# A change to a kernel

A Trainium2 kernel in Tile. Each change is traced through the code before it is run; then its result is given, and at the end why.

## The inputs

From the reference program:

~~~python
D_MODEL = 1024
BATCH = 1
SEQ = 512
DEPTH = 1
CHUNK = 128
MLP_GROUPS = 8
MLP_GROUP_DIM = 128
MLP_WIDTH = MLP_GROUPS * MLP_GROUP_DIM
WINDOW = 128
N_Q_HEADS = 16
N_KV_HEADS = 2
HEAD_DIM = 64
Q_PER_KV = N_Q_HEADS // N_KV_HEADS
ATTN_WIDTH = N_Q_HEADS * HEAD_DIM
KV_WIDTH = N_KV_HEADS * HEAD_DIM
N_BRANCHES = 2
SPLITS = (2 * MLP_WIDTH,
          2 * MLP_WIDTH + ATTN_WIDTH,
          2 * MLP_WIDTH + ATTN_WIDTH + KV_WIDTH,
          2 * MLP_WIDTH + ATTN_WIDTH + 2 * KV_WIDTH)
IN_COLS = 2 * MLP_WIDTH + ATTN_WIDTH + 2 * KV_WIDTH + N_BRANCHES * D_MODEL
PEER_HEADS = 8
PEER_NKEYS = 128
PEER_EXPERTS = PEER_NKEYS * PEER_NKEYS
PEER_TOPK = 16
PEER_QDIM = 256
PEER_HALF = PEER_QDIM // 2
PEER_BLOCK = 128
ALPHA = (2.0 * DEPTH) ** 0.25
BETA = (8.0 * DEPTH) ** -0.25
LN_EPS = 1e-5
N_MOD = 6
kernel_name = 'hybrid_gmlp_swa_peer_block'
_drawn_inputs = setup_inputs
def setup_inputs(seed: int = 0) -> dict:
    key = jax.random.key(seed)
    ks = jax.random.split(key, 24)
    nrm = lambda k, shape, s: jax.random.normal(k, shape, jnp.float32) * s
    L, D = DEPTH, D_MODEL
    return {
        'x': nrm(ks[0], (BATCH, SEQ, D), 1.0),
        'c': nrm(ks[1], (BATCH, D), 1.0),
        'w_ada': nrm(ks[2], (L, D, N_MOD * D), 0.1 * D ** -0.5),
        'b_ada': nrm(ks[3], (L, N_MOD * D), 0.02),
        'w_in': nrm(ks[4], (L, D, IN_COLS), D ** -0.5),
        'lnv_g': 1.0 + nrm(ks[5], (L, MLP_WIDTH), 0.02),
        'lnv_b': nrm(ks[6], (L, MLP_WIDTH), 0.02),
        'w_spatial': nrm(ks[7], (L, MLP_GROUPS, CHUNK, CHUNK), CHUNK ** -0.5),
        'b_spatial': 1.0 + nrm(ks[8], (L, MLP_GROUPS, CHUNK), 0.1),
        'attn_sinks': nrm(ks[9], (L, N_Q_HEADS), 0.5),
        'w_proj_a': nrm(ks[10], (L, MLP_WIDTH, D), BETA * MLP_WIDTH ** -0.5),
        'w_proj_b': nrm(ks[11], (L, ATTN_WIDTH, D), BETA * ATTN_WIDTH ** -0.5),
        'w_out': nrm(ks[12], (L, D, D), BETA * D ** -0.5),
        'ln1_g': 1.0 + nrm(ks[13], (L, D), 0.02),
        'ln1_b': nrm(ks[14], (L, D), 0.02),
        'w_pq': nrm(ks[15], (L, D, PEER_HEADS * PEER_QDIM), D ** -0.5),
        'sub_keys1': nrm(ks[16], (L, PEER_HEADS, PEER_NKEYS, PEER_HALF), PEER_HALF ** -0.5),
        'sub_keys2': nrm(ks[17], (L, PEER_HEADS, PEER_NKEYS, PEER_HALF), PEER_HALF ** -0.5),
        'peer_u': nrm(ks[18], (L, PEER_EXPERTS, D), D ** -0.5),
        'peer_v': nrm(ks[19], (L, PEER_EXPERTS, D), BETA * PEER_HEADS ** -0.5),
        'ln2_g': 1.0 + nrm(ks[20], (L, D), 0.02),
        'ln2_b': nrm(ks[21], (L, D), 0.02),
    }
def setup_inputs(seed=0):
    import zlib
    import numpy as np
    out = dict(_drawn_inputs(seed))
    spreads = {}
    factors = {'b_ada': 3.206,
     'lnv_g': 33.676,
     'lnv_b': 32.658,
     'b_spatial': 4.131,
     'attn_sinks': 152.515,
     'ln2_g': 25.683,
     'ln2_b': 23.953,
     'w_proj_b': 3.41}
    for name, (base, spread) in spreads.items():
        noise = np.random.default_rng([zlib.crc32(name.encode()), seed]).standard_normal(out[name].shape)
        drawn = base * np.exp(spread * noise) if base else spread * noise
        out[name] = __import__('jax').numpy.asarray(drawn.astype(out[name].dtype))
    for name, factor in factors.items():
        out[name] = (out[name] * factor).astype(out[name].dtype)
    return out
~~~

## The kernel

This version passes the check below.

~~~python
from contextlib import ExitStack
import concourse.bass as bass
import concourse.tile as tile
from concourse import mybir
from concourse._compat import with_exitstack
from concourse.masks import make_identity
F32 = mybir.dt.float32
F32R = mybir.dt.float32r
F16 = mybir.dt.float16
I32 = mybir.dt.int32
U32 = mybir.dt.uint32
AF = mybir.ActivationFunctionType
ALU = mybir.AluOpType
AX = mybir.AxisListType
P = 128
D = 1024
S = 512
NK = D // P
NT = S // P
ALPHA = 2.0 ** 0.25
EPS = 1e-5
NEG = -3.4028234663852886e38
DENSE = 3
SD = DENSE * P
TG = 16
NTAIL = 4
UPUMP = 2.7
GUV = 2.9
GU = 0
NPRE = 2
PLO = 2
QPUMP = 5.5
GPUMP = 5
VDLY = 2
NRES = 21
GR = 1.1
NACT = 4
NEV = 8
EXPD = 3
class Split:
    def __init__(self, hi, lo):
        self.hi, self.lo = hi, lo
    def __getitem__(self, idx):
        return Split(self.hi[idx], self.lo[idx])
@with_exitstack
def block_kernel(ctx, tc, I, out):
    nc = tc.nc
    PS = bass.MemoryType.PSUM
    def mm3(ps, pairs):
        n = len(pairs)
        for i, (l, r) in enumerate(pairs):
            nc.tensor.matmul(ps, l.hi, r.hi, start=(i == 0), stop=False)
            nc.tensor.matmul(ps, l.hi, r.lo, start=False, stop=False)
            last = nc.tensor.matmul(ps, l.lo, r.hi, start=False, stop=(i == n - 1))
        return last
    const = ctx.enter_context(tc.tile_pool(name="const", bufs=1, reuse_waits="tile"))
    ident = const.tile([P, P], F32, name="ident")
    make_identity(nc, ident)
    ones = const.tile([P, P], F32, name="ones")
    nc.gpsimd.memset(ones, 1.0)
    eps = const.tile([P, 1], F32, name="eps")
    nc.gpsimd.memset(eps, EPS)
    mod = const.tile([P, 48], F32, name="mod")
    badac = const.tile([P, 48], F32, name="badac")
    nc.scalar.dma_start(badac, I["b_ada"])
    ln1c = const.tile([P, 2, NK], F32, name="ln1c")
    nc.scalar.dma_start(ln1c, I["ln1c"])
    G2c = const.tile([P, NK], F32, name="G2c")
    B2c = const.tile([P, NK], F32, name="B2c")
    dram = ctx.enter_context(tc.tile_pool(name="dram", bufs=1, space=bass.MemoryType.DRAM))
    NCH = P
    Gpad = dram.tile([SD // TG, P * NCH * TG + 1024], F32, name="Gd")
    Gd = Gpad[:, 0:P * NCH * TG].rearrange("g (p i t) -> g p i t", p=P, i=NCH)
    Ad = dram.tile([NCH, P, SD], F32, name="Ad")
    rowsD = dram.tile([4, D], F32, name="rowsD")
    keep = ctx.enter_context(tc.tile_pool(name="keep", bufs=1, reuse_waits="tile"))
    def big(pool, tag, nm, dt=F32R):
        return pool.tile([P, NK, S], dt, name=nm, tag=tag, bufs=1)
    def ln_stats(pool, src, nm):
        st = pool.tile([P, 2, 6], F32, name=f"st{nm}", tag="lnst", bufs=2)
        for hh in range(2):
            nc.vector.bn_stats(st[:, hh, :], src[:, hh * 512:(hh + 1) * 512])
        mv = pool.tile([P, 2], F32, name=f"mv{nm}", tag="lnmv", bufs=2)
        nc.vector.bn_aggr(mv, st)
        rs = pool.tile([P, 1], F32, name=f"rs{nm}", tag="lnrs", bufs=2)
        nc.scalar.activation(rs, mv[:, 1:2], AF.Sqrt, bias=eps)
        nc.vector.reciprocal(rs, rs)
        return mv, rs
    def ln_apply(pool, dst, src, nm):
        mv, rs = ln_stats(pool, src, nm)
        nc.vector.tensor_scalar(dst, src, mv[:, 0:1], rs, op0=ALU.subtract, op1=ALU.mult)
    with ExitStack() as fr:
        fp = fr.enter_context(tc.tile_pool(name="fp", bufs=1, reuse_waits="tile"))
        wp = fr.enter_context(tc.tile_pool(name="wp", bufs=1, reuse_waits="tile"))
        def load_split(src, nm):
            raw = wp.tile([P, NK * P], F32, name=f"raw{nm}", tag="raw", bufs=4)
            nc.sync.dma_start(raw, src)
            hi = wp.tile([P, NK, P], F32R, name=f"whi{nm}", tag="whi", bufs=2)
            lo = wp.tile([P, NK, P], F32R, name=f"wlo{nm}", tag="wlo", bufs=2)
            hf = hi.rearrange("p k c -> p (k c)")
            nc.scalar.activation(hf, raw, AF.Copy)
            nc.vector.tensor_sub(lo.rearrange("p k c -> p (k c)"), raw, hf.bitcast(F32))
            return Split(hi, lo)
        def load_split_wide(src, nm, tags):
            w = Split(big(fp, tags[0], f"wwhi{nm}"), big(fp, tags[1], f"wwlo{nm}"))
            for j in range(4):
                raw = wp.tile([P, 2, 512], F32, name=f"raww{nm}_{j}", tag="raw", bufs=4)
                nc.sync.dma_start(raw, src[:, 2 * j:2 * j + 2, :])
                js = slice(2 * j, 2 * j + 2)
                nc.scalar.activation(w.hi[:, js, :], raw, AF.Copy)
                nc.vector.tensor_sub(w.lo[:, js, :], raw, w.hi[:, js, :].bitcast(F32))
            return w
        cs = wp.tile([P, D], F32, name="cs")
        crow = wp.tile([1, D], F32, name="crow", tag="raw", bufs=4)
        nc.sync.dma_start(crow, I["c"].unsqueeze(0))
        pmm = fr.enter_context(tc.tile_pool(name="pmm", bufs=1, space=PS, reuse_waits="tile"))
        psc = pmm.tile([P, D], F32, name="psc", tag="ss", bufs=1)
        for hh in range(2):
            nc.tensor.matmul(psc[:, hh * 512:(hh + 1) * 512], ones[0:1, :], crow[:, hh * 512:(hh + 1) * 512],
                             start=True, stop=True)
        nc.scalar.activation(cs, psc, AF.Silu)
        def mod_chunk(j):
            wa = wp.tile([P, D], F32, name=f"wa{j}", tag="raw", bufs=4)
            nc.sync.dma_start(wa, I["w_ada"][j])
            nc.vector.scalar_tensor_tensor(wa, wa, 1.0, cs, op0=ALU.mult, op1=ALU.mult,
                                           accum_out=mod[:, j:j + 1])
        hT = Split(big(keep, "A", "hThi"), big(keep, "B", "hTlo"))
        def bank(tag, bufs, nm):
            return pmm.tile([P, 512], F32, name=nm, tag=tag, bufs=bufs)
        def proj_T(w, act, nm):
            ps = bank("mm", 3, nm)
            mm3(ps, [(w[:, k, :], act[:, k, :]) for k in range(NK)])
            return ps
        wf4 = Split(big(fp, "C", "w4hi"), big(fp, "D", "w4lo"))
        xt = big(fp, "F", "xt", F32)
        raw4 = fp.tile([P, 4, NK, P], F32, name="raw4", tag="G", bufs=1)
        early = []
        def early_w(i, src):
            raw = raw4[:, i]
            nc.sync.dma_start(raw, src.rearrange("p (k c) -> p k c", k=NK))
            w = wf4[:, :, i * P:(i + 1) * P]
            nc.scalar.activation(w.hi, raw, AF.Copy)
            nc.gpsimd.tensor_sub(w.lo, raw, w.hi.bitcast(F32))
            early.append((w, bank("mm", 3, f"pse{i}") if i < 3 else bank("tr", 2, f"pse{i}")))
        def early_w2(j, tag):
            early.append((load_split(I["w_q"][j], f"q{j}"), bank(*tag, f"psq{j}")))
        first = [I["w_k"], I["w_v"], I["w_q"][0], I["w_q"][1]]
        for k in range(NK):
            mod_chunk(k)
            mod_chunk(8 + k)
            if k % 2 == 0:
                nc.sync.dma_start(xt[:, k:k + 2, :], I["xT"][:, k:k + 2, :])
            if k < 4:
                early_w(k, first[k])
            elif k < 6:
                early_w2(k - 2, ("tr", 2) if k == 4 else ("po", 1))
            nc.vector.tensor_add(mod[:, k:k + 1], mod[:, k:k + 1], badac[:, k:k + 1])
            nc.vector.tensor_scalar(mod[:, 8 + k:9 + k], mod[:, 8 + k:9 + k], badac[:, 8 + k:9 + k], 1.0,
                                    op0=ALU.add, op1=ALU.add)
            ht = wp.tile([P, S], F32, name=f"ht{k}", tag="ht", bufs=2)
            nc.scalar.activation(ht, xt[:, k, :], AF.Identity, scale=mod[:, 8 + k:9 + k], bias=mod[:, k:k + 1])
            nc.scalar.activation(hT.hi[:, k, :], ht, AF.Copy)
            nc.vector.tensor_sub(hT.lo[:, k, :], ht, hT.hi[:, k, :].bitcast(F32))
        for k in range(NK):
            for w, ps in early:
                nc.tensor.matmul(ps, w.hi[:, k, :], hT.hi[:, k, :], start=(k == 0), stop=False)
                nc.tensor.matmul(ps, w.hi[:, k, :], hT.lo[:, k, :], start=False, stop=False)
                nc.tensor.matmul(ps, w.lo[:, k, :], hT.hi[:, k, :], start=False, stop=(k == NK - 1))
        att = ExitStack()
        ap_ = att.enter_context(tc.tile_pool(name="att", bufs=1, reuse_waits="tile"))
        kd = [ap_.tile([P, S], F32, name=f"kd{i}") for i in range(2)]
        ps = early[0][1]
        nc.scalar.copy(kd[0][0:64, :], ps[0:64, :])
        nc.scalar.copy(kd[1][64:128, :], ps[64:128, :])
        nc.gpsimd.dma_start(kd[0][64:128, :], kd[0][0:64, :])
        nc.gpsimd.dma_start(kd[1][0:64, :], kd[1][64:128, :])
        vT = ap_.tile([P, S], F32, name="vT", tag="pc", bufs=2)
        nc.scalar.copy(vT, early[1][1])
        qT = big(keep, "E", "qT", F32)
        for j in range(NK):
            ps = early[2 + j][1] if j < 4 else proj_T(load_split(I["w_q"][j], f"q{j}"), hT, f"psq{j}")
            nc.scalar.activation(qT[:, j, :], ps, AF.Copy, scale=0.125)
        vn = ap_.tile([P, NT, P], F32, name="vn")
        ps = bank("tr", 2, "psvn")
        for t in range(NT):
            nc.tensor.transpose(ps[:, t * P:(t + 1) * P], vT[:, t * P:(t + 1) * P], ident)
        nc.scalar.copy(vn.rearrange("p t c -> p (t c)"), ps)
        mcur = ap_.tile([P, P], F32, name="mcur")
        nc.gpsimd.affine_select(mcur, ones, pattern=[[-1, P]], compare_op=ALU.is_ge, fill=0.0, base=0,
                                channel_multiplier=1)
        mcurT = ap_.tile([P, P], F32, name="mcurT")
        nc.gpsimd.affine_select(mcurT, ones, pattern=[[1, P]], compare_op=ALU.is_ge, fill=0.0, base=0,
                                channel_multiplier=-1)
        mcur_i = ap_.tile([P, 4, P], I32, name="mcur_i")
        for j in range(4):
            nc.vector.tensor_copy(mcur_i[:, j, :], mcur)
        sink = ap_.tile([P, 16], F32, name="sink")
        nc.scalar.dma_start(sink, I["sinks"].partition_broadcast(P))
        oT = Split(big(fp, "C", "oThi"), big(fp, "D", "oTlo"))
        def attn_group(n, gh):
            nm = f"{n}_{gh}"
            kv = gh // 2
            sm = ap_.tile([P, 4, P], F32, name=f"sm{nm}", tag="sm", bufs=2)
            pss = pmm.tile([P, 4, 256], F32, name=f"pss{nm}", tag="ss", bufs=1)
            for i in range(4):
                h = 4 * gh + 2 * (i % 2) + i // 2
                r0 = 64 * (h % 2)
                lq = qT[r0:r0 + 64, h // 2, n * P:(n + 1) * P]
                if n > 0:
                    nc.tensor.matmul(pss[:, i, :], lq, kd[kv][r0:r0 + 64, (n - 1) * P:(n + 1) * P],
                                     start=True, stop=True)
                else:
                    nc.tensor.matmul(pss[:, i, P:], lq, kd[kv][r0:r0 + 64, 0:P], start=True, stop=True)
            if n > 0:
                nc.scalar.copy(sm, pss[:, :, 0:P])
            else:
                nc.gpsimd.memset(sm, NEG)
            nc.vector.copy_predicated(sm, mcur_i, pss[:, :, P:])
            st = ap_.tile([P, 4, 4], F32, name=f"ast{nm}", tag="ast", bufs=2)
            m, nm_, z, es = (st[:, i, :] for i in range(4))
            sk = sink[:, 4 * gh:4 * gh + 4]
            nc.vector.tensor_reduce(m, sm, AX.X, ALU.max)
            nc.vector.tensor_max(m, m, sk)
            nc.vector.tensor_scalar(nm_, m, -1.0, None, op0=ALU.mult)
            nc.vector.tensor_sub(es, sk, m)
            nc.scalar.activation(es, es, AF.Exp)
            for i in range(4):
                nc.scalar.activation(sm[:, i, :], sm[:, i, :], AF.Exp, bias=nm_[:, i:i + 1],
                                     accum_out=z[:, i:i + 1])
            nc.vector.tensor_add(z, z, es)
            nc.vector.reciprocal(z, z)
            nc.vector.tensor_mul(sm, sm, z.unsqueeze(2).to_broadcast([P, 4, P]))
            pt = bank("tr", 2, f"pt{nm}")
            for i in range(4):
                nc.tensor.transpose(pt[:, i * P:(i + 1) * P], sm[:, i, :], ident)
            ptv = pt.rearrange("p (h q) -> p h q", h=4)
            pc = ap_.tile([P, 4, P], F32, name=f"pc{nm}", tag="pc", bufs=2)
            nc.vector.tensor_mul(pc, ptv, mcurT.unsqueeze(1).to_broadcast([P, 4, P]))
            po = bank("po", 1, f"po{nm}")
            vs = slice(kv * 64, kv * 64 + 64)
            if n > 0:
                pp = ap_.tile([P, 4, P], F32, name=f"pp{nm}", tag="pp", bufs=2)
                nc.vector.tensor_sub(pp, ptv, pc)
            for par in range(2):
                o = po[par * 64:par * 64 + 64, 0:256].rearrange("p (a q) -> p a q", a=2)
                nc.tensor.matmul(o, vn[:, n, vs], pc[:, 2 * par:2 * par + 2, :], start=True, stop=(n == 0))
                if n > 0:
                    nc.tensor.matmul(o, vn[:, n - 1, vs], pp[:, 2 * par:2 * par + 2, :], start=False, stop=True)
            pv = po[:, 0:256].rearrange("p (a q) -> p a q", a=2)
            dst = (slice(None), slice(2 * gh, 2 * gh + 2), slice(n * P, (n + 1) * P))
            nc.scalar.copy(oT.hi[dst], pv)
            nc.vector.tensor_sub(oT.lo[dst], pv, oT.hi[dst].bitcast(F32))
        vln = fp.tile([P, NT, D], F32, name="vln", tag="F", bufs=1)
        w = None
        for n in range(NT):
            for gh in range(4):
                attn_group(n, gh)
                u = 4 * n + gh
                if u % 8 == 0:
                    w = load_split_wide(I["w_gv"][u // 8], f"gv{u // 8}", ("G", "H"))
                if u % 2 == 1:
                    t = (u % 8) // 2
                    ps = bank("mm", 3, f"psgv{u}")
                    mm3(ps, [(hT[:, k, t * P:(t + 1) * P], w[:, k, :]) for k in range(NK)])
                    nc.scalar.activation(vln[:, t, (u // 8) * 512:(u // 8) * 512 + 512], ps, AF.Gelu)
        att.close()
        sp_ = ExitStack()
        sp = sp_.enter_context(tc.tile_pool(name="sp", bufs=1, reuse_waits="tile"))
        lnv = sp.tile([P, 2, D], F32, name="lnv")
        nc.sync.dma_start(lnv, I["lnv"].partition_broadcast(P))
        bsr = sp.tile([P, 8, P], F32, name="bsr")
        nc.sync.dma_start(bsr, I["b_sp"].partition_broadcast(P))
        wst = sp.tile([P, 8, P], F32, name="wst")
        nc.sync.dma_start(wst, I["w_sp"])
        nc.gpsimd.affine_select(wst, wst, pattern=[[0, 8], [1, P]], compare_op=ALU.is_ge, fill=0.0, base=0,
                                channel_multiplier=-1)
        uT = big(keep, "E", "uT", F32)
        for j in range(NK):
            ps = proj_T(load_split(I["w_u"][j], f"u{j}"), hT, f"psu{j}")
            nc.scalar.activation(uT[:, j, :], ps, AF.Gelu)
            if j % 2 == 0:
                t = j // 2
                ln_apply(sp, vln[:, t, :], vln[:, t, :], f"v{t}")
                nc.vector.tensor_mul(vln[:, t, :], vln[:, t, :], lnv[:, 0, :])
                nc.vector.tensor_add(vln[:, t, :], vln[:, t, :], lnv[:, 1, :])
        aT = Split(big(fp, "G", "aThi"), big(fp, "H", "aTlo"))
        for g in range(8):
            ps = bank("tr", 2, f"pssp{g}")
            for c in range(NT):
                nc.tensor.matmul(ps[:, c * P:(c + 1) * P], vln[:, c, g * P:(g + 1) * P], wst[:, g, :],
                                 start=True, stop=True)
            mx = sp.tile([P, NT, P], F32, name=f"mx{g}", tag="mx", bufs=2)
            nc.vector.tensor_add(mx, ps.rearrange("p (c t) -> p c t", c=NT),
                                 bsr[:, g, :].unsqueeze(1).to_broadcast([P, NT, P]))
            mf = mx.rearrange("p c t -> p (c t)")
            nc.vector.tensor_mul(mf, mf, uT[:, g, :])
            nc.scalar.activation(aT.hi[:, g, :], mf, AF.Copy)
            nc.vector.tensor_sub(aT.lo[:, g, :], mf, aT.hi[:, g, :].bitcast(F32))
        sp_.close()
        gp = fr.enter_context(tc.tile_pool(name="gp", bufs=1, reuse_waits="tile"))
        part = big(keep, "E", "part", F32)
        for j in range(NK):
            ps = proj_T(load_split(I["w_gate"][8 + j], f"gb{j}"), hT, f"psgb{j}")
            gt = gp.tile([P, S], F32, name=f"gb{j}", tag="g", bufs=2)
            nc.scalar.activation(gt, ps, AF.Sigmoid)
            for i in range(16 + 4 * j, 20 + 4 * j):
                mod_chunk(i)
            ps = proj_T(load_split(I["w_pb"][j], f"pb{j}"), oT, f"pspb{j}")
            nc.vector.tensor_mul(part[:, j, :], ps, gt)
        nc.vector.tensor_add(mod[:, 16:48], mod[:, 16:48], badac[:, 16:48])
        nc.vector.tensor_scalar(mod[:, 16:24], mod[:, 16:24], 1.0, None, op0=ALU.add)
        nc.vector.tensor_scalar(mod[:, 32:48], mod[:, 32:48], 1.0, None, op0=ALU.add)
        nc.vector.tensor_mul(G2c, ln1c[:, 0, :], mod[:, 32:40])
        nc.vector.tensor_mul(B2c, ln1c[:, 1, :], mod[:, 32:40])
        nc.vector.tensor_add(B2c, B2c, mod[:, 24:32])
        mT = Split(fp.tile([P, NK, S], F32R, name="mThi", tag="F", bufs=1),
                   gp.tile([P, NK, S], F32R, name="mTlo"))
        m4 = gp.tile([P, 4, NK], F32, name="m4")
        for i, src in enumerate((mod[:, 16:24], mod[:, 40:48], G2c, B2c)):
            nc.vector.tensor_copy(m4[:, i, :], src)
        pst = bank("tr", 2, "pst")
        nc.tensor.transpose(pst[0:32, 0:P], m4.rearrange("p a k -> p (a k)"), ident)
        m4t = gp.tile([32, P], F32, name="m4t")
        nc.scalar.copy(m4t, pst[0:32, 0:P])
        nc.sync.dma_start(rowsD.rearrange("a (k c) -> (a k) c", k=NK), m4t)
        gt1r = gp.tile([P, D], F32, name="gt1r")
        nc.sync.dma_start(gt1r, rowsD[0].partition_broadcast(P))
        wo = [None, None]
        for j in range(NK):
            if j == 4:
                wo[0] = load_split_wide(I["w_out"][0], "wo0", ("C", "D"))
            ps = proj_T(load_split(I["w_gate"][j], f"ga{j}"), hT, f"psga{j}")
            gt = gp.tile([P, S], F32, name=f"ga{j}", tag="g", bufs=2)
            nc.scalar.activation(gt, ps, AF.Sigmoid)
            ps = proj_T(load_split(I["w_pa"][j], f"pa{j}"), aT, f"pspa{j}")
            mt = gp.tile([P, S], F32, name=f"mt{j}", tag="mt", bufs=2)
            nc.vector.tensor_mul(mt, ps, gt)
            nc.vector.tensor_add(mt, mt, part[:, j, :])
            nc.scalar.activation(mT.hi[:, j, :], mt, AF.Copy)
            nc.vector.tensor_sub(mT.lo[:, j, :], mt, mT.hi[:, j, :].bitcast(F32))
        wo[1] = load_split_wide(I["w_out"][1], "wo1", ("G", "H"))
        xhat = keep.tile([P, NT, D], F32, name="xhat", tag="E", bufs=1)
        h2T = Split(big(keep, "A", "h2Thi"), big(keep, "B", "h2Tlo"))
        def early_U(i):
            w = load_split(I["uT"][i], f"U{i}")
            ps = pmm.tile([P, D], F32, name=f"psU{i}", tag="ss", bufs=1)[:, 0:SD]
            mm3(ps, [(w[:, k, :], h2T[:, k, 0:SD]) for k in range(NK)])
            a = gp.tile([P, S], F32, name=f"act{i}", tag="mt", bufs=2)[:, 0:SD]
            nc.scalar.activation(a, ps, AF.Gelu)
            nc.sync.dma_start(Ad[i], a)
        for hh in range(2):
            for t in range(NT):
                ps = bank("mm", 3, f"pso{hh}{t}")
                mm3(ps, [(mT[:, k, t * P:(t + 1) * P], wo[hh][:, k, :]) for k in range(NK)])
                if hh == 1 and t == NT - 1:
                    for i in range(NPRE):
                        early_U(i)
                z = xhat[:, t, hh * 512:(hh + 1) * 512]
                xr = gp.tile([P, 512], F32, name=f"xr{hh}{t}", tag="xr", bufs=2)
                nc.sync.dma_start(xr, I["x"][t * P:(t + 1) * P, hh * 512:(hh + 1) * 512])
                nc.vector.tensor_mul(z, ps, gt1r[:, hh * 512:(hh + 1) * 512])
                nc.vector.scalar_tensor_tensor(z, xr, ALPHA, z, op0=ALU.mult, op1=ALU.add)
                if hh == 0:
                    continue
                ln_apply(gp, xhat[:, t, :], xhat[:, t, :], f"x{t}")
                for kh in range(2):
                    pt = bank("tr", 2, f"ptx{t}{kh}")
                    hf = gp.tile([P, 4, P], F32, name=f"hf{t}{kh}", tag="hf", bufs=2)
                    for k4 in range(4):
                        k = 4 * kh + k4
                        nc.tensor.transpose(pt[:, k4 * P:(k4 + 1) * P], xhat[:, t, k * P:(k + 1) * P], ident)
                    for k4 in range(4):
                        k = 4 * kh + k4
                        if k < NEV:
                            nc.scalar.activation(hf[:, k4, :], pt[:, k4 * P:(k4 + 1) * P], AF.Identity,
                                                 scale=G2c[:, k:k + 1], bias=B2c[:, k:k + 1])
                        else:
                            nc.vector.tensor_scalar(hf[:, k4, :], pt[:, k4 * P:(k4 + 1) * P], G2c[:, k:k + 1],
                                                    B2c[:, k:k + 1], op0=ALU.mult, op1=ALU.add)
                    dst = (slice(None), slice(4 * kh, 4 * kh + 4), slice(t * P, (t + 1) * P))
                    nc.scalar.activation(h2T.hi[dst], hf, AF.Copy)
                    nc.vector.tensor_sub(h2T.lo[dst], hf, h2T.hi[dst].bitcast(F32))
    pw = ctx.enter_context(tc.tile_pool(name="pw", bufs=1, reuse_waits="tile"))
    actp = ctx.enter_context(tc.tile_pool(name="actp", bufs=1, reuse_waits="tile"))
    gat = ctx.enter_context(tc.tile_pool(name="gat", bufs=1, reuse_waits="tile"))
    pu = ctx.enter_context(tc.tile_pool(name="pu", bufs=1, space=PS, reuse_waits="tile"))
    last = {}
    def behind(ins, other):
        tc.add_manual_dep(ins.ins, other.ins.name,
                          mybir.DependencyInfo(mybir.DependencyClass.NoSync, mybir.DependencyReason.DATA))
    def paced(ins):
        behind(ins, last["dve"])
    def load_split2(src, nm, pool=None):
        raw = pw.tile([P, NK * P], F32, name=f"raw{nm}", tag="raw", bufs=4)
        last["dma"] = nc.sync.dma_start(raw, src)
        hi = (pool or pw).tile([P, NK * P], F32R, name=f"hi{nm}", tag="hi", bufs=1 if pool else 3)
        lo = (pool or pw).tile([P, NK * P], F32R, name=f"lo{nm}", tag="lo", bufs=1 if pool else 3)
        h = nc.scalar.activation(hi, raw, AF.Copy)
        if "expn" in last:
            last["expn"] -= 1
            if last["expn"] == 0:
                behind(last["exp"], h)
        if last.get("pool"):
            nc.gpsimd.tensor_sub(lo, raw, hi.bitcast(F32))
        else:
            last["dve"] = nc.vector.tensor_sub(lo, raw, hi.bitcast(F32))
        return Split(hi, lo)
    i1s = gat.tile([P, NT, P], F32, name="i1s")
    i2s = gat.tile([P, NT, P], F32, name="i2s")
    gs = gat.tile([P, NT, P], F32, name="gs")
    scs = gat.tile([P, NT, P], F32, name="scs")
    bg = []
    credit = [0.0]
    def pump(us):
        credit[0] += us
        while credit[0] > 0 and bg:
            try:
                credit[0] -= next(bg[0])
            except StopIteration:
                bg.pop(0)
    def raw_row(nm):
        return pw.tile([P, D], F32, name=nm, tag="raw", bufs=4)
    h2n = gat.tile([P, D], F32, name="h2n", tag="facc0", bufs=1)
    def rows_x1():
        g2r, b2r = raw_row("g2r"), raw_row("b2r")
        nc.sync.dma_start(g2r, rowsD[2].partition_broadcast(P))
        nc.sync.dma_start(b2r, rowsD[3].partition_broadcast(P))
        nc.vector.tensor_mul(h2n, xhat[:, DENSE, :], g2r)
        nc.vector.tensor_add(h2n, h2n, b2r)
        yield 2.4
        g1, b1 = raw_row("g1"), raw_row("b1")
        nc.sync.dma_start(g1, I["ln1r"][0].partition_broadcast(P))
        nc.sync.dma_start(b1, I["ln1r"][1].partition_broadcast(P))
        for t in range(NT):
            nc.vector.tensor_mul(xhat[:, t, :], xhat[:, t, :], g1)
            nc.vector.tensor_add(xhat[:, t, :], xhat[:, t, :], b1)
            yield 2.4
    tk = ExitStack()
    tp = tk.enter_context(tc.tile_pool(name="tp", bufs=1, reuse_waits="tile"))
    pq = tk.enter_context(tc.tile_pool(name="pq", bufs=1, space=PS, reuse_waits="tile"))
    sall = tp.tile([P, 16, NT, P], F32, name="sall")
    subk = tp.tile([P, 2, 8, P], F32, name="subk")
    nc.sync.dma_start(subk, I["subk"])
    io16i = tp.tile([P, 16], I32, name="io16i")
    nc.gpsimd.iota(io16i, pattern=[[1, 16]], base=0, channel_multiplier=0)
    io16 = tp.tile([P, 16, P], F16, name="io16")
    nc.vector.tensor_copy(io16, io16i.unsqueeze(2).to_broadcast([P, 16, P]))
    def query(h, half):
        nm = f"{h}_{half}"
        w = load_split2(I["w_pq"][2 * h + half], f"pq{nm}")
        ps = pu.tile([P, S], F32, name=f"psq{nm}", tag="mm", bufs=2)
        wv = Split(w.hi.rearrange("p (k c) -> p k c", k=NK), w.lo.rearrange("p (k c) -> p k c", k=NK))
        mm3(ps, [(wv[:, k, :], h2T[:, k, :]) for k in range(NK)])
        qt = tp.tile([P, S], F32, name=f"qt{nm}", tag="qt", bufs=2)
        nc.scalar.copy(qt, ps)
        return qt
    def scores(h, half, qt):
        pss = pq.tile([P, NT, P], F32, name=f"pssc{h}_{half}", tag="s", bufs=2)
        for t in range(NT):
            nc.tensor.matmul(pss[:, t, :], qt[:, t * P:(t + 1) * P], subk[:, half, h, :], start=True, stop=True)
        nc.scalar.copy(sall[:, 2 * h + half, :, :], pss)
    def top16(vals, idx, src, n, nm):
        nc.vector.max(vals[:, 0:8], src)
        nc.vector.max_index(idx[:, 0:8], vals[:, 0:8], src)
        rest_ = tp.tile([P, n], F32, name=f"rst{nm}", tag=f"rst{n}", bufs=2)
        nc.vector.match_replace(rest_, vals[:, 0:8], src, NEG)
        nc.vector.max(vals[:, 8:16], rest_)
        nc.vector.max_index(idx[:, 8:16], vals[:, 8:16], rest_)
    def topk(nm, n, src, dst):
        def tl(what, shape, dt):
            return tp.tile(shape, dt, name=f"{what}{nm}", tag=f"{what}_{n}", bufs=2 if n == DENSE else 1)
        v = [tl(f"v{i}", [P, n, 16], F32) for i in range(2)]
        ix = [tl(f"ix{i}", [P, n, 16], U32) for i in range(2)]
        for half in range(2):
            for j in range(n):
                top16(v[half][:, j, :], ix[half][:, j, :], src(half, j), P, f"{nm}{half}{j}")
                yield 1.02
        cand = tl("cand", [P, n, 17, 8], F32)
        nc.vector.tensor_tensor(cand[:, :, 0:2, :].rearrange("p t a b -> p t (a b)"), v[1],
                                v[0][:, :, 0:1].to_broadcast([P, n, 16]), op=ALU.add)
        nc.vector.tensor_tensor(cand[:, :, 2:17, :], v[0][:, :, 1:16].unsqueeze(3).to_broadcast([P, n, 15, 8]),
                                v[1][:, :, 0:8].unsqueeze(2).to_broadcast([P, n, 15, 8]), op=ALU.add)
        yield 0.12 + 0.14 * n
        sc = dst(scs)
        pos = tl("pos", [P, n, 16], U32)
        for j in range(n):
            top16(sc[:, j, :], pos[:, j, :], cand[:, j].rearrange("p a b -> p (a b)"), 136, f"c{nm}{j}")
            yield 1.06
        r = tl("r", [P, n, 16], U32)
        ab = [tl(f"ab{i}", [P, n, 16], F16) for i in range(2)]
        nc.vector.tensor_scalar(r, pos, 3, None, op0=ALU.logical_shift_right)
        nc.vector.tensor_scalar(ab[0], r, 1, 0, op0=ALU.subtract, op1=ALU.max)
        nc.vector.scalar_tensor_tensor(ab[1], ab[0], 1.0, ab[0], op0=ALU.min, op1=ALU.add)
        nc.vector.scalar_tensor_tensor(ab[1], ab[1], -8.0, pos, op0=ALU.mult, op1=ALU.add)
        yield 0.4
        for i, to in ((0, i1s), (1, i2s)):
            ixf = tl("ixf", [P, n, 16], F16)
            nc.vector.tensor_copy(ixf, ix[i])
            oh = tl("ohl", [P, 16, n * 16], F16)
            nc.vector.tensor_tensor(oh, io16[:, :, 0:16 * n],
                                    ab[i].rearrange("p t k -> p (t k)").unsqueeze(1).to_broadcast([P, 16, 16 * n]),
                                    op=ALU.is_equal)
            o4 = oh.rearrange("p j (t k) -> p j t k", t=n)
            nc.vector.tensor_mul(o4, o4, ixf.rearrange("p t j -> p j t").unsqueeze(3).to_broadcast([P, 16, n, 16]))
            yield 0.2 + 0.42 * n
            for m in (8, 4, 2):
                nc.vector.tensor_add(oh[:, 0:m, :], oh[:, 0:m, :], oh[:, m:2 * m, :])
            nc.vector.tensor_add(dst(to), oh[:, 0, :].rearrange("p (t k) -> p t k", t=n),
                                 oh[:, 1, :].rearrange("p (t k) -> p t k", t=n))
            yield 0.2 + 0.14 * n
    def softmax():
        lanes = NT * 8
        s3, g3 = (a.rearrange("p t (h k) -> p (t h) k", k=16) for a in (scs, gs))
        nc.vector.tensor_tensor(g3, s3, s3[:, :, 0:1].to_broadcast([P, lanes, 16]), op=ALU.subtract)
        last["exp"] = nc.scalar.activation(gs, gs, AF.Exp)
        last["expn"] = EXPD
        z = tp.tile([P, lanes], F32, name="z")
        nc.vector.tensor_reduce(z, g3, AX.X, ALU.add)
        nc.vector.reciprocal(z, z)
        nc.vector.tensor_mul(g3, g3, z.unsqueeze(2).to_broadcast([P, lanes, 16]))
        yield 1.9
    def topk_head(h):
        return topk(f"h{h}_", DENSE, lambda half, j: sall[:, 2 * h + half, j, :],
                    lambda a: a[:, 0:DENSE, 16 * h:16 * h + 16])
    def topk_last():
        return topk("l_", 8, lambda half, j: sall[:, 2 * j + half, DENSE, :],
                    lambda a: a[:, DENSE, :].rearrange("p (h k) -> p h k", h=8))
    def spread():
        gb = ExitStack()
        gpool = gb.enter_context(tc.tile_pool(name="gpool", bufs=1, reuse_waits="tile"))
        pg = gb.enter_context(tc.tile_pool(name="pg", bufs=1, space=PS, reuse_waits="tile"))
        ioi = gpool.tile([P, P], I32, name="ioi")
        nc.gpsimd.iota(ioi, pattern=[[1, P]], base=0, channel_multiplier=0)
        io = gpool.tile([P, P, 2], F16, name="io")
        nc.vector.tensor_copy(io, ioi.unsqueeze(2).to_broadcast([P, P, 2]))
        shp = [P, TG // 2, P, 2]
        for t in range(DENSE):
            pt = pg.tile([P, 3, P], F32, name=f"ptg{t}", tag="ptg", bufs=1)
            for i, src in enumerate((i1s, i2s, gs)):
                nc.tensor.transpose(pt[:, i, :], src[:, t, :], ident)
            iT = gpool.tile([P, 2, P], F16, name=f"iT{t}", tag="iT", bufs=2)
            nc.scalar.copy(iT, pt[:, 0:2, :])
            gT = gpool.tile([P, 2, P], F16, name=f"gT{t}", tag="gT", bufs=2)
            nc.scalar.activation(gT[:, 0, :], pt[:, 2, :], AF.Copy, scale=32768.0)
            nc.vector.scalar_tensor_tensor(gT[:, 1, :], pt[:, 2, :], 32768.0, gT[:, 0, :], op0=ALU.mult,
                                           op1=ALU.subtract)
            gl = gpool.tile([P, P], F32, name=f"gl{t}", tag="gl", bufs=2)
            nc.vector.tensor_copy(gl, gT[:, 1, :])
            yield 0.4
            for q in range(P // TG):
                nm = f"{t}_{q}"
                def tok(a, n=TG):
                    return (a[:, q * TG:q * TG + n].rearrange("p (a b) -> p a b", b=2).unsqueeze(2)
                            .to_broadcast([P, n // 2, P, 2]))
                oh = [gpool.tile(shp, F16, name=f"oh{i}_{nm}", tag=f"oh{i}", bufs=2) for i in range(3)]
                iob = io.unsqueeze(1).to_broadcast(shp)
                nc.vector.tensor_tensor(oh[0], iob, tok(iT[:, 1, :]), op=ALU.is_equal)
                nc.vector.tensor_tensor(oh[1], iob, tok(iT[:, 0, :]), op=ALU.is_equal)
                yield 2.3
                nv = TG - NACT
                nc.vector.tensor_tensor(oh[2][:, 0:nv // 2], oh[1][:, 0:nv // 2], tok(gT[:, 1, :], nv), op=ALU.mult)
                for k in range(nv, TG):
                    nc.scalar.activation(oh[2][:, k // 2, :, k % 2], oh[1][:, k // 2, :, k % 2], AF.Copy,
                                         scale=gl[:, q * TG + k:q * TG + k + 1])
                nc.vector.tensor_tensor(oh[1], oh[1], tok(gT[:, 0, :]), op=ALU.mult)
                yield 2.3
                stg = gpool.tile([P, NCH, TG], F32, name=f"stg{nm}", tag="stg", bufs=2)
                for b in range(TG // 4):
                    ps = pg.tile([P, 4, P], F32, name=f"psg{nm}_{b}", tag="psg", bufs=5)
                    for i in range(4):
                        k = 4 * b + i
                        sel = (slice(None), k // 2, slice(None), k % 2)
                        nc.tensor.matmul(ps[:, i, :], oh[0][sel], oh[1][sel], start=True, stop=False)
                        nc.tensor.matmul(ps[:, i, :], oh[0][sel], oh[2][sel], start=False, stop=True)
                    nc.scalar.activation(stg[:, :, 4 * b:4 * b + 4].rearrange("p i t -> p t i"), ps, AF.Copy,
                                         scale=1.0 / 32768.0)
                nc.sync.dma_start(Gd[t * (P // TG) + q], stg)
                yield 0.1
        gb.close()
    wg = gat.tile([P, P], F32, name="wg")
    def gather():
        idx = gat.tile([P, P], I32, name="idx")
        nc.vector.scalar_tensor_tensor(idx, i1s[:, DENSE, :], 128.0, i2s[:, DENSE, :], op0=ALU.mult, op1=ALU.add)
        for s in range(P):
            rows = gat.tile([P, D], F32, name=f"ru{s}", tag="rows", bufs=4)
            nc.gpsimd.indirect_dma_start(out=rows, out_offset=None, in_=I["peer_u"],
                                         in_offset=bass.IndirectOffsetOnAxis(ap=idx[:, s:s + 1], axis=0))
            paced(nc.vector.scalar_tensor_tensor(rows, rows, 1.0, h2n, op0=ALU.mult, op1=ALU.mult,
                                                 accum_out=wg[:, s:s + 1]))
            yield 1.2
        facc = [gat.tile([P, D], F32, name=f"facc{i}", tag=f"facc{i}", bufs=1) for i in range(2)]
        nc.scalar.activation(wg, wg, AF.Gelu)
        nc.vector.tensor_mul(wg, wg, gs[:, DENSE, :])
        yield 0.2
        for s in range(P):
            rows = gat.tile([P, D], F32, name=f"rv{s}", tag="rows", bufs=4)
            nc.gpsimd.indirect_dma_start(out=rows, out_offset=None, in_=I["peer_v"],
                                         in_offset=bass.IndirectOffsetOnAxis(ap=idx[:, s:s + 1], axis=0))
            fa = facc[s % 2]
            if s < 2:
                nc.vector.tensor_scalar(fa, rows, wg[:, s:s + 1], None, op0=ALU.mult)
            else:
                paced(nc.vector.scalar_tensor_tensor(fa, rows, wg[:, s:s + 1], fa, op0=ALU.mult, op1=ALU.add))
            yield 1.2
        nc.vector.tensor_add(facc[0], facc[0], facc[1])
        yield 1.2
        finish(DENSE, [facc[0][:, 0:512], facc[0][:, 512:1024]])
        yield 10
    def U_chunk(i, keep_act, to=None):
        w = load_split2(I["uT"][i], f"U{i}")
        ps = pu.tile([P, SD], F32, name=f"psU{i}", tag="mm", bufs=2)
        wv = Split(w.hi.rearrange("p (k c) -> p k c", k=NK), w.lo.rearrange("p (k c) -> p k c", k=NK))
        last["U"] = mm3(ps, [(wv[:, k, :], h2T[:, k, 0:SD]) for k in range(NK)])
        a = to if to is not None else actp.tile([P, SD], F32, name=f"act{i}", tag="act", bufs=4)
        nc.scalar.activation(a, ps, AF.Gelu)
        if not keep_act:
            nc.sync.dma_start(Ad[i], a)
        return a
    def finish(t, halves):
        vp, rows = vs["lp"], vs["rows"]
        z = xhat[:, t, :]
        tmp = vp.tile([P, D], F32, name=f"fin{t}", tag="fin", bufs=1)
        for hh in range(2):
            hs = slice(hh * 512, (hh + 1) * 512)
            nc.vector.tensor_mul(tmp[:, hs], halves[hh], rows[0][:, hs])
            nc.vector.scalar_tensor_tensor(z[:, hs], z[:, hs], ALPHA, tmp[:, hs], op0=ALU.mult, op1=ALU.add)
        mv, rs = ln_stats(vp, z, f"o{t}")
        for hh in range(2):
            hs = slice(hh * 512, (hh + 1) * 512)
            nc.vector.scalar_tensor_tensor(z[:, hs], z[:, hs], mv[:, 0:1], rows[1][:, hs], op0=ALU.subtract,
                                           op1=ALU.mult)
            nc.vector.scalar_tensor_tensor(z[:, hs], z[:, hs], rs, rows[2][:, hs], op0=ALU.mult, op1=ALU.add)
            nc.sync.dma_start(out[t * P:(t + 1) * P, hs], z[:, hs])
    vs = {}
    def open_v():
        vp = ctx.enter_context(tc.tile_pool(name="vp", bufs=1, reuse_waits="tile"))
        pa = ctx.enter_context(tc.tile_pool(name="pa", bufs=1, space=PS, reuse_waits="tile"))
        vs["vp"] = vp
        vs["acc"] = [[pa.tile([P, 512], F32, name=f"acc{t}{n}") for n in range(2)] for t in range(DENSE)]
    def open_late():
        lp = ctx.enter_context(tc.tile_pool(name="lp", bufs=1, side="right", reuse_waits="tile"))
        vs["lp"] = lp
        vs["rows"] = [lp.tile([P, D], F32, name=f"fr{i}") for i in range(3)]
        nc.sync.dma_start(vs["rows"][0], rowsD[1].partition_broadcast(P))
        for i in range(2):
            nc.sync.dma_start(vs["rows"][1 + i], I["ln2r"][i].partition_broadcast(P))
    gcur = {}
    def load_G(run):
        g = vs["vp"].tile([P, SD // TG, 8, TG], F32, name=f"G{run[0]}", tag="G", bufs=2)
        for lo, hi in ((0, 16), (16, 22), (22, 24)) if not gcur else ((0, 24),):
            nc.sync.dma_start(g[:, lo:hi, 0:len(run), :],
                              Gd[lo:hi, :, run[0]:run[-1] + 1, :].rearrange("g p i t -> p g i t"))
        for j, i in enumerate(run):
            gcur[i] = g[:, :, j, :]
    def V_chunk(i, a, n_done):
        vp = vs["vp"]
        g = gcur[i]
        w = load_split2(I["peer_v"][i * P:(i + 1) * P, :], f"V{i}", vs["lp"] if n_done == NCH - NTAIL else None)
        wf = vp.tile([P, SD], F32, name=f"wf{i}", tag="wf", bufs=2)
        nc.vector.tensor_mul(wf.rearrange("p (g t) -> p g t", t=TG), a.rearrange("p (g t) -> p g t", t=TG),
                             g)
        wsp = Split(vp.tile([P, SD], F32R, name=f"wh{i}", tag="wh", bufs=NTAIL),
                    vp.tile([P, SD], F32R, name=f"wl{i}", tag="wl", bufs=NTAIL))
        nc.scalar.activation(wsp.hi, wf, AF.Copy)
        nc.vector.tensor_sub(wsp.lo, wf, wsp.hi.bitcast(F32))
        if n_done >= NCH - NTAIL:
            tail.append((wsp, w))
            return
        for t in range(DENSE):
            for n in range(2):
                V_products(t, n, wsp, w, n_done == 0, False)
    tail = []
    def V_products(t, n, wsp, w, st, sp_):
        l = wsp[:, t * P:(t + 1) * P]
        r = w[:, n * 512:(n + 1) * 512]
        acc = vs["acc"][t][n]
        m = nc.tensor.matmul(acc, l.hi, r.hi, start=st, stop=False)
        if st:
            behind(m, last["U"])
        nc.tensor.matmul(acc, l.hi, r.lo, start=False, stop=False)
        nc.tensor.matmul(acc, l.lo, r.hi, start=False, stop=sp_)
    last["pool"] = PLO > 0
    qt = query(0, 0)
    for j in range(16):
        nxt = query((j + 1) // 2, (j + 1) % 2) if j < 15 else U_chunk(NPRE, False)
        scores(j // 2, j % 2, qt)
        qt = nxt
        if j % 2 == 1:
            bg.append(topk_head(j // 2))
        pump(QPUMP)
    done = []
    res = {}
    def end_topk():
        tk.close()
        last["pool"] = PLO > 1
        res["stack"] = ExitStack()
        rp = res["stack"].enter_context(tc.tile_pool(name="rp", bufs=1, side="right", reuse_waits="tile"))
        res["tile"] = rp.tile([P, NRES, SD], F32, name="res")
        res["ids"] = []
        return
        yield
    def end_spread():
        done.append(1)
        last["pool"] = False
        return
        yield
    bg += [topk_last(), softmax(), end_topk(), spread(), end_spread(), rows_x1()]
    gt = gather()
    n_g = 0
    spilled = list(range(NPRE + 1))
    n_v = 0
    def pump_gather(n):
        nonlocal n_g
        for _ in range(int(n_g + n) - int(n_g)):
            next(gt, None)
        n_g += n
    def runs(ids):
        out_ = []
        for i in ids:
            if out_ and len(out_[-1]) < 8 and out_[-1][-1] == i - 1:
                out_[-1].append(i)
            else:
                out_.append([i])
        return out_
    i = NPRE + 1
    while i < NCH and len(res.get("ids", [])) < NRES and not done or not res:
        if res:
            U_chunk(i, True, res["tile"][:, len(res["ids"]), :])
            res["ids"].append(i)
            pump(GPUMP)
        else:
            U_chunk(i, False)
            spilled.append(i)
            pump(UPUMP + 1.2 * bool(last.get("pool")))
        i += 1
    while not done:
        U_chunk(i, False)
        spilled.append(i)
        pump(GPUMP)
        i += 1
    open_v()
    vruns = runs(res["ids"])
    load_G(vruns[0])
    for _ in range(VDLY):
        U_chunk(i, False)
        spilled.append(i)
        pump(2.7)
        i += 1
    nres = 0
    for n, run in enumerate(vruns):
        if n:
            load_G(run)
        for j in run:
            V_chunk(j, res["tile"][:, nres, :], n_v)
            nres += 1
            n_v += 1
            pump(2)
            pump_gather(GR)
    res["stack"].close()
    open_late()
    pend = None
    for run in runs(range(i, NCH)):
        load_G(run)
        for j in run:
            a = U_chunk(j, True)
            if pend is not None:
                V_chunk(*pend, n_v)
                n_v += 1
            pend = (j, a)
            pump(2)
            pump_gather(GUV)
    V_chunk(*pend, n_v)
    n_v += 1
    left = 260 - n_g
    for run in runs(spilled):
        load_G(run)
        for j in run:
            if (j - run[0]) % 4 == 0:
                n = min(4, run[-1] + 1 - j)
                ar = vs["lp"].tile([P, 4, SD], F32, name=f"ar{j}", tag="ar", bufs=2)
                d = nc.sync.dma_start(ar[:, 0:n, :], Ad[j:j + n].rearrange("i p t -> p i t"))
                behind(d, last["dma"])
            V_chunk(j, ar[:, (j - run[0]) % 4, :], n_v)
            n_v += 1
            pump_gather(left / (len(spilled) - 6))
    pump(1e9)
    pump_gather(300)
    for t in range(DENSE):
        for n in range(2):
            for m, (wsp, w) in enumerate(tail):
                V_products(t, n, wsp, w, False, m == NTAIL - 1)
        finish(t, vs["acc"][t])
def _layouts(i):
    import numpy as np
    g = {k: np.asarray(v) for k, v in i.items()}
    c = np.ascontiguousarray
    def colchunks(w, n):
        return c(w.reshape(8, 128, n, 128).transpose(2, 1, 0, 3).reshape(n, 128, 1024))
    def wide(w, n):
        return c(w.reshape(8, 128, n, 512).transpose(2, 1, 0, 3))
    def col(v):
        return v.reshape(-1, 128).T
    x = g["x"][0]
    wi = g["w_in"][0]
    a = {}
    a["xT"] = c(x.T.reshape(8, 128, 512).transpose(1, 0, 2))
    a["x"] = c(x)
    a["c"] = c(g["c"][0])
    a["w_ada"] = c(g["w_ada"][0].T.reshape(48, 128, 1024))
    a["b_ada"] = c(col(g["b_ada"][0]))
    a["w_gv"] = wide(wi[:, 1024:2048], 2)
    a["w_u"] = colchunks(wi[:, 0:1024], 8)
    a["w_q"] = colchunks(wi[:, 2048:3072], 8)
    a["w_k"] = colchunks(wi[:, 3072:3200], 1)[0]
    a["w_v"] = colchunks(wi[:, 3200:3328], 1)[0]
    a["w_gate"] = colchunks(wi[:, 3328:5376], 16)
    a["sinks"] = c(g["attn_sinks"][0].reshape(4, 2, 2).transpose(0, 2, 1).reshape(16))
    a["ln1c"] = c(np.stack([col(g["ln1_g"][0]), col(g["ln1_b"][0])], 1))
    a["lnv"] = c(np.stack([g["lnv_g"][0], g["lnv_b"][0]]))
    a["b_sp"] = c(g["b_spatial"][0])
    a["w_sp"] = c(g["w_spatial"][0].transpose(2, 0, 1))
    a["w_pa"] = colchunks(g["w_proj_a"][0], 8)
    a["w_pb"] = colchunks(g["w_proj_b"][0], 8)
    a["w_out"] = wide(g["w_out"][0], 2)
    a["ln1r"] = c(np.stack([g["ln1_g"][0], g["ln1_b"][0]]))
    a["ln2r"] = c(np.stack([g["ln2_g"][0], g["ln2_b"][0]]))
    a["w_pq"] = colchunks(g["w_pq"][0], 16)
    a["subk"] = c(np.stack([g["sub_keys1"][0], g["sub_keys2"][0]]).transpose(3, 0, 1, 2))
    a["uT"] = c(g["peer_u"][0].reshape(128, 128, 8, 128).transpose(0, 3, 2, 1).reshape(128, 128, 1024))
    a["peer_u"] = c(g["peer_u"][0])
    a["peer_v"] = c(g["peer_v"][0])
    return a
def kernel(**inputs):
    import concourse.bacc as _bacc
    import concourse.tile as _tile
    from concourse.bass_utils import run_bass_kernel_spmd as _run
    nc = _bacc.Bacc("TRN2", target_bir_lowering=False, num_devices=1)
    arrays, args = {}, {}
    for name, a in _layouts(inputs).items():
        arrays[f"in_{name}_dram"] = a
        args[name] = nc.dram_tensor(f"in_{name}_dram", a.shape, mybir.dt.from_np(a.dtype),
                                    kind="ExternalInput").ap()
    out = nc.dram_tensor("out_0_dram", (S, D), F32, kind="ExternalOutput").ap()
    with _tile.TileContext(nc) as tc:
        block_kernel(tc, args, out)
    r = _run(nc, [arrays], core_ids=[0])
    return r.results[0]["out_0_dram"].reshape(1, S, D)
~~~

## The check

Each version is built for the chip and then run in the instruction-level simulator with its race detector on. The run must end, and the outputs must be finite and agree with the reference within bounds. A version can fail by a data race, a semaphore race, a deadlock, NaN or inf, wrong values, a read of memory that it has not written, or a refusal by the build. The simulator fills memory that was never written with NaN and refuses most reads of bytes that still belong to an earlier tile. Tile gives a tile its slot at its first write; tiles of one tag take their slots in the order in which the code first writes them, while other ready work may be reordered; a deadlock over slots is found when the kernel is built. The race detector takes semaphore waits and drains, with what follows from them, as order. Queue order serves between TensorE's matmuls and transposes, except in the row-tile case below; on another engine it does not order a compute instruction's write after an earlier compute instruction's read, whatever the distance. It also counts as data races, when nothing orders them, two engines on one PSUM bank and 32-partition quadrant, reads included; two matmuls from different row tiles of one tiling mode into one bank and quadrant; and two Pool instructions in which different Q7 cores both read or both write the same 16 partitions, the cores being counted from each operand's start partition. A wait on an engine's compute instruction covers its earlier compute instructions. Most reads of SBUF or PSUM bytes last written under another tensor's name are refused, padding included.

## Change 1, to the kernel above

~~~diff
--- before.py
+++ after.py
@@ -24,6 +24,7 @@
 SD = DENSE * P
 TG = 16
 NTAIL = 4
+FPOOL = {0: 2, 1: 2, 2: 0}
 UPUMP = 2.7
 GUV = 2.9
 GU = 0
@@ -627,9 +628,10 @@
         mv, rs = ln_stats(vp, z, f"o{t}")
         for hh in range(2):
             hs = slice(hh * 512, (hh + 1) * 512)
-            nc.vector.scalar_tensor_tensor(z[:, hs], z[:, hs], mv[:, 0:1], rows[1][:, hs], op0=ALU.subtract,
-                                           op1=ALU.mult)
-            nc.vector.scalar_tensor_tensor(z[:, hs], z[:, hs], rs, rows[2][:, hs], op0=ALU.mult, op1=ALU.add)
+            eng = nc.gpsimd if hh >= 2 - FPOOL.get(t, 0) else nc.vector
+            eng.scalar_tensor_tensor(z[:, hs], z[:, hs], mv[:, 0:1], rows[1][:, hs], op0=ALU.subtract,
+                                     op1=ALU.mult)
+            eng.scalar_tensor_tensor(z[:, hs], z[:, hs], rs, rows[2][:, hs], op0=ALU.mult, op1=ALU.add)
             nc.sync.dma_start(out[t * P:(t + 1) * P, hs], z[:, hs])
     vs = {}
     def open_v():
~~~

### Trace

1. Hunks in diff order.
 - Hunk one adds `FPOOL = {0: 2, 1: 2, 2: 0}`, a Python constant that allocates nothing.
 - Hunk two, inside `finish`, picks `eng` per half and issues the two last `scalar_tensor_tensor` instructions on it. It touches the `xhat` slice `z`, `mv` and `rs` (tags lnmv and lnrs, two slots each), `rows[1]` and `rows[2]`, and the output DMA that reads `z`. No shape, tag or byte count changes.

2. Which calls move? The test is `hh >= 2 - FPOOL.get(t, 0)`. For t=0 and t=1 it is `hh >= 0`, so both halves go to GpSimd. For t=2 it is `hh >= 2`, so both stay on VectorE. `finish(DENSE, ...)` has t=3, which is absent from the dict, so get returns 0 and it stays on VectorE. Eight instructions move in all, and the name `eng` is bound on every trip.

3. Are the operands legal for GpSimd memory? In `finish(0, vs["acc"][0])` the `halves` are PSUM banks, and GpSimd has no PSUM port. Their reader is `nc.vector.tensor_mul(tmp[:, hs], halves[hh], rows[0][:, hs])`, which the diff leaves on VectorE. The moved instructions read `z` (pool `keep`), `mv`, `rs` and `rows` (pool `lp`). All are F32 in SBUF, with 128 partitions starting at 0. The PSUM question closes on that unchanged line.

4. Is the instruction form itself accepted on GpSimd? It takes two tensors, one [P,1] pointer scalar and two arithmetic operations, with no accumulator output. The Trainium skill describes GpSimd's two-input elementwise path as slower than VectorE's, but does not name this fused form for that engine. The printed kernel shows `nc.gpsimd.tensor_sub` with F32 inputs, and shows the fused form only on VectorE. Nothing printed refuses it, and nothing printed proves acceptance, so a build refusal remains a residual risk.

5. Who writes the bytes before the first moved read? For t=0, VectorE writes `z` in the loop `nc.vector.scalar_tensor_tensor(z[:, hs], z[:, hs], ALPHA, ...)`. `ln_stats` fills `mv` by `bn_aggr`; ScalarE writes `rs`, then `nc.vector.reciprocal(rs, rs)` rewrites it. `open_late` loads `rows[1]` and `rows[2]` by DMA. Every one is a tracked tile under the same name, so Tile gives GpSimd waits on VectorE and on those DMAs. No raw access escapes tracking.

6. Is the chain inside GpSimd safe? The first instruction writes `z[:, hs]`, and the second reads and rewrites it. The Trainium skill warns that consecutive Pool instructions are no barrier between Q7 cores when one reads partitions another core wrote. Here every operand starts at partition 0, so core k handles partitions 16k to 16k+15 in both instructions; no different cores meet on the same partitions. The read-after-write is also a dependency that Tile tracks. The halves are columns 0 to 511 and 512 to 1023, disjoint. The output DMA `nc.sync.dma_start(out[...], z[:, hs])` now depends on a GpSimd writer, which Tile sees at the access.

7. Do small slots get reused under a slow GpSimd reader? Tag lnmv in `lp` is first written in the order t=3, 0, 1, 2: slots 0, 1, 0, 1. The drain `pump_gather(300)` precedes the tail loop, which fixes t=3 first. The t=2 `mv` takes the slot of t=0, whose last readers are now GpSimd instructions, so VectorE must wait for them. The release depends on all accessors, so that wait is generated. lnrs goes the same way. `fin` has one slot, but only VectorE reads and writes it.

8. Can that wait close a cycle? GpSimd's t=0 work needs only earlier VectorE results and row DMAs. It needs nothing from t=2. GpSimd's earlier queue holds the gathers, which finish without the t=0 results. TensorE's products for t=1 and t=2 use other `acc` tiles. The graph runs forward, so no deadlock follows.

9. Do the values change? The expression stays `(z - mean) * g`, then `(z * rs) + b`, in F32, with the same operand order. The integer-only GpSimd add path is not involved. GpSimd sharing SBUF ports with VectorE costs time and leaves results alone.

10. Weighing: no data race, stale slot, cycle or value change was found. The riskiest new access is GpSimd's in-place rewrite of `z` feeding the output DMA; the common partition start of `z[:, hs]` and Tile's tracking of it close that. The fault ranked first among those remaining is a build refusal of the fused form on GpSimd, possible but not shown by any line. The forecast is a pass.

Verdict before the run: it passes the check (chance of passing: 70 in 100).

### Result

The version was refused by the build.

~~~text
ValueError: I-15642: Engine Pool is invalid for TensorScalarPtr instruction. Must be DVE. A scalar_tensor_tensor runs only on the Vector engine (DVE), and the compiler refuses the program. Use nc.vector.scalar_tensor_tensor
  line 847, in kernel: block_kernel(tc, args, out)
  line 794, in block_kernel: finish(t, vs["acc"][t])
  line 632, in finish: eng.scalar_tensor_tensor(z[:, hs], z[:, hs], mv[:, 0:1], rows[1][:, hs], op0=ALU.subtract,
~~~

## Trying a fix

Step 4 left this fault open as its residual risk: line 632, reached from `finish(t, vs["acc"][t])` at line 794, issues `eng.scalar_tensor_tensor` with `eng` as `nc.gpsimd`, and the build allows TensorScalarPtr only on DVE. The second fused line has the same slip; Pool needs plain two-tensor instructions.

~~~diff
--- before.py
+++ after.py
@@ -629,8 +629,13 @@
         for hh in range(2):
             hs = slice(hh * 512, (hh + 1) * 512)
-            eng = nc.gpsimd if hh >= 2 - FPOOL.get(t, 0) else nc.vector
-            eng.scalar_tensor_tensor(z[:, hs], z[:, hs], mv[:, 0:1], rows[1][:, hs], op0=ALU.subtract,
-                                     op1=ALU.mult)
-            eng.scalar_tensor_tensor(z[:, hs], z[:, hs], rs, rows[2][:, hs], op0=ALU.mult, op1=ALU.add)
+            if hh >= 2 - FPOOL.get(t, 0):
+                nc.gpsimd.tensor_sub(z[:, hs], z[:, hs], mv[:, 0:1].to_broadcast([P, 512]))
+                nc.gpsimd.tensor_mul(z[:, hs], z[:, hs], rows[1][:, hs])
+                nc.gpsimd.tensor_mul(z[:, hs], z[:, hs], rs[:, 0:1].to_broadcast([P, 512]))
+                nc.gpsimd.tensor_add(z[:, hs], z[:, hs], rows[2][:, hs])
+            else:
+                nc.vector.scalar_tensor_tensor(z[:, hs], z[:, hs], mv[:, 0:1], rows[1][:, hs], op0=ALU.subtract,
+                                               op1=ALU.mult)
+                nc.vector.scalar_tensor_tensor(z[:, hs], z[:, hs], rs, rows[2][:, hs], op0=ALU.mult, op1=ALU.add)
             nc.sync.dma_start(out[t * P:(t + 1) * P, hs], z[:, hs])
     vs = {}
~~~

Each Pool half becomes four tensor-tensor instructions, the family of the printed `nc.gpsimd.tensor_sub`; `mv` and `rs` are broadcast along the free dimension, so no pointer scalar remains. The order of arithmetic is unchanged and no tile is added. All operands start at partition 0 and Tile tracks the in-place chain. The new risk is that Pool refuses a broadcast operand or `tensor_mul`, which has no printed Pool use; that is small, so a pass is expected. Chance of passing: 91 in 100.

The patched version passed the check.

The run confirms that the build accepts two-tensor instructions with a broadcast operand on Pool and that the outputs stay within bounds; the patched version was not run on a chip. The patch cures the fault. It gives up the fused form: eight Pool instructions become sixteen, with no order added by hand. "Pool needs plain two-tensor instructions" goes beyond the message, which bars only `scalar_tensor_tensor`. No other printed place needs mending.

## Why change 1 failed

The rule that decides the case comes from the message: the fused form `scalar_tensor_tensor` exists only on VectorE. Before the change both lines named `nc.vector`, and that alone protected them.

The first call of `finish`, in `gather`, has t=3 and stays on VectorE. The refusal comes at the first of the eight moved instructions, at t=0 and hh=0; the other seven are not reached.

On a chip. The build refuses this version, so no program exists and nothing reaches a chip.

The trace in hindsight. Step 4 asked the deciding question and left it open: "nothing printed proves acceptance, so a build refusal remains a residual risk". Step 10 ranked that refusal first and still forecast a pass, treating the lack of a stated ban as weak evidence of support.

The printed code leaned the other way. Every `scalar_tensor_tensor` in the passing kernel is on `nc.vector`, while the elementwise arithmetic on `nc.gpsimd` is plain `tensor_sub`. No line printed before the run states the ban, so the code gave suspicion only, and the message settles it.

Step 2's count of eight moved instructions is right. Step 3 checked only the operands (memory, dtype, partitions), which says nothing of the opcode. Steps 5 to 8 reason about a program that was never built. The patched version puts its Pool work on the same tiles and passes, which agrees with their ordering claims but does not test them for the fused form.

To carry over. When a change moves an instruction to another engine, check that this engine has that instruction before checking its operands and order; `scalar_tensor_tensor` belongs to VectorE only, so the same work on GpSimd needs other instructions, and the split into `tensor_sub`, `tensor_mul` and `tensor_add` is one that passed here.
